# A change to a kernel

A Trainium2 kernel in Tile. Each change is traced through the code before it is run; then its result is given, and at the end why.

## The inputs

From the reference program:

~~~python
D_MODEL = 1024
BATCH = 1
SEQ = 512
DEPTH = 2
GRID_W = 64
CTX_LEN = 256
N_MOD = 9
FFN_HIDDEN = 2816
NORM_EPS = 1e-6
ROPE_THETA = 10000.0
Q_BLOCK = 128
DIFF_HEADS = 4
DIFF_HD = 64
MLA_HEADS = 4
MLA_Q_RANK = 256
MLA_KV_RANK = 128
MLA_NOPE = 128
MLA_ROPE = 64
MLA_V = 128
MLA_SCALE = (MLA_NOPE + MLA_ROPE) ** -0.5
SSD_HEADS = 16
SSD_HD = 64
SSD_INNER = SSD_HEADS * SSD_HD
SSD_GROUPS = 4
SSD_STATE = 128
SSD_CONV = 5
SSD_CHUNK = 128
NA_HEADS = 8
NA_HD = 64
NA_WIN_R = 8
NA_WIN_C = 16
DIFF_W = DIFF_HEADS * 2 * DIFF_HD
MLA_OUT = MLA_HEADS * MLA_V
AB_SIZES = (DIFF_W, DIFF_W, DIFF_W, MLA_Q_RANK, MLA_KV_RANK, MLA_ROPE)
IN_AB = DIFF_W * 3 + MLA_Q_RANK + MLA_KV_RANK + MLA_ROPE
MIX_AB = DIFF_W + MLA_OUT
SSD_CONV_CH = SSD_INNER + 2 * SSD_GROUPS * SSD_STATE
NA_W = NA_HEADS * NA_HD
CD_SIZES = (SSD_INNER, SSD_CONV_CH, 2 * SSD_HEADS, NA_W, NA_W, NA_W)
IN_CD = SSD_INNER + SSD_CONV_CH + 2 * SSD_HEADS + 3 * NA_W
MIX_CD = SSD_INNER + NA_W
~~~

The reference program's inputs, by name, type and shape:

~~~text
x: float32 [1, 512, 1024]
c: float32 [1, 1024]
ctx: float32 [1, 256, 1024]
c_ctx: float32 [1024]
w_mod: float32 [2, 1024, 9216]
b_mod: float32 [2, 9216]
g_ffn1: float32 [2, 1024]
w_ffn1_in: float32 [2, 1024, 5632]
w_ffn1_out: float32 [2, 2816, 1024]
g_mix: float32 [2, 1024]
g_ffn2: float32 [2, 1024]
w_ffn2_in: float32 [2, 1024, 5632]
w_ffn2_out: float32 [2, 2816, 1024]
ab_w_in: float32 [1, 1024, 1984]
ab_lam_q1: float32 [1, 64]
ab_lam_k1: float32 [1, 64]
ab_lam_q2: float32 [1, 64]
ab_lam_k2: float32 [1, 64]
ab_g_subln: float32 [1, 128]
ab_g_q: float32 [1, 256]
ab_w_uq: float32 [1, 256, 768]
ab_g_kv: float32 [1, 128]
ab_w_ukv: float32 [1, 128, 1024]
ab_w_out: float32 [1, 1024, 1024]
cd_w_in: float32 [1, 1024, 4640]
cd_conv_w: float32 [1, 5, 2048]
cd_conv_b: float32 [1, 2048]
cd_dt_bias: float32 [1, 2, 16]
cd_a_log: float32 [1, 2, 16]
cd_d_skip: float32 [1, 2, 16]
cd_g_norm: float32 [1, 1024]
cd_rpb: float32 [1, 8, 15, 31]
cd_w_out: float32 [1, 1536, 1024]
g_final: float32 [1024]
~~~

## The kernel

This version passes the check below. Parts that the changes do not touch are left out, as marked.

~~~python
import math
from contextlib import ExitStack, nullcontext
import numpy as np
import concourse.bass as bass
import concourse.tile as tile
from concourse import mybir
F32 = mybir.dt.float32
F32R = mybir.dt.float32r
BF16 = mybir.dt.bfloat16
AF = mybir.ActivationFunctionType
ALU = mybir.AluOpType
AX = mybir.AxisListType
P = 128
D = 1024
KD = D // P
NX = 512
NC = 256
T = NX + NC
FF = 2816
NFT = FF // P
EPS = 1e-6
GRID_W = 64
SLOT = 774
NU = 39
STREAMS = ((0, 0, NX), (1, NX, NC))
FINE = ((0, 0, 256), (0, 256, 256), (1, NX, NC))
def fine(streams):
    return FINE if len(streams) == 2 else FINE[:2]
class Acc:
    def __init__(self, parts):
        self.parts = parts
    def at(self, m, c0, n):
        for (p0, ap) in self.parts:
            if p0 <= c0 and c0 + n <= p0 + ap.shape[-1]:
                return ap[:m, c0 - p0:c0 - p0 + n]
        raise AssertionError
    def pieces(self, total):
        out = []
        for (p0, ap) in self.parts:
            n = min(ap.shape[-1], total - p0)
            if n > 0:
                out.append((p0, n, ap[:, :n]))
        return out
MLA_SCALE = 192.0 ** -0.5
LAMBDA_INIT = 0.8 - 0.6 * math.exp(0.0)
ROT = [(i + 16) % 32 for i in range(32)]
CONST_COLS = 128 + 256 + 2 + 2
class Hybrid:
    def __init__(self, es, tc, a):
        self.tc, self.nc, self.a = tc, tc.nc, a
        pool = lambda n, b, **k: es.enter_context(tc.tile_pool(name=n, bufs=b, **k))
# ... lines 52 to 65 left out
    def u(self, n=T, dt=F32, name="u"):
        t = self.pu.tile([P, SLOT], dt, tag="u", name=name)
        return t[:, :n]
    def sm(self, n, name, bufs=None, dt=F32):
        k = {} if bufs is None else {"bufs": bufs}
        return self.psm.tile([P, n], dt, tag=f"sm_{name}", name=name, **k)
    def ps(self, name="ps"):
        return self.pps.tile([P, 1024], F32, tag="ps", name=name)
    def pb(self, name="pb"):
        return self.ppb.tile([P, 512], F32, tag="pb", name=name)
    def wraw(self, src):
        n = src.shape[-1]
        r = self.pwr.tile([P, 1024], F32, tag="wr", name="wraw")[:, :n]
        if self.held:
            self.held -= 1
            with self.tc.issue_after(self.gate.ins):
                self.nc.sync.dma_start(r, src)
        else:
            self.nc.sync.dma_start(r, src)
        return r
    def wload(self, src, pool=False):
        nc = self.nc
        n = src.shape[-1]
        r = self.wraw(src)
        H = self.pwh.tile([P, 1024], F32R, tag="wH", name="wH")[:, :n]
        L = self.pwh.tile([P, 1024], F32R, tag="wL", name="wL")[:, :n]
        nc.scalar.copy(H, r)
        (nc.gpsimd if pool else nc.vector).tensor_tensor(L, r, H.bitcast(F32), ALU.subtract)
        return H, L
    def wfeed(self, srcs):
        self.wsrcs.extend(srcs)
    def wahead(self, n):
        while len(self.wq) < n and self.wsrcs:
            self.wq.append(self.wload(self.wsrcs.pop(0)))
    def wtake(self, n):
        self.wahead(n)
        out, self.wq = self.wq[:n], self.wq[n:]
        return out
    def mm3(self, out, l, r, start, stop):
        mm = self.nc.tensor.matmul
        mm(out, l[0], r[0], start=start, stop=False)
        mm(out, l[0], r[1], start=False, stop=False)
        mm(out, l[1], r[0], start=False, stop=stop)
    def acc2(self, name):
        return Acc([(0, self.ps(name))])
    def acc2b(self, name):
        return Acc([(0, self.pb(name)), (NX, self.pb(name))])
    def accs(self, n, name):
        return [self.acc2(name) if i < 2 else self.acc2b(name) for i in range(n)]
    def proj_k(self, blocks, streams, rhs, nk, ready):
        for k in range(nk):
            next(ready)
            for acc, (WH, WL), w0, wk, m in blocks:
                lo = w0 + wk * k
                for (s, c0, n) in streams:
                    self.mm3(acc.at(m, c0, n), (WH[:, lo:lo + m], WL[:, lo:lo + m]),
                             (rhs[0][k][:, c0:c0 + n], rhs[1][k][:, c0:c0 + n]), k == 0, k == nk - 1)
    def proj(self, blocks, streams, rhs, nk, ks=None):
        for (s, c0, n) in streams:
            for k in ks or range(nk):
                for acc, (WH, WL), w0, wk, m in blocks:
                    lo = w0 + wk * k
                    self.mm3(acc.at(m, c0, n), (WH[:, lo:lo + m], WL[:, lo:lo + m]),
                             (rhs[0][k][:, c0:c0 + n], rhs[1][k][:, c0:c0 + n]), k == 0, k == nk - 1)
    def split(self, src, H, L, pool=False):
        nc = self.nc
        nc.scalar.copy(H, src)
        (nc.gpsimd if pool else nc.vector).tensor_tensor(L, src, H.bitcast(F32), ALU.subtract)
    def stacked(self, f, n, key, name):
        nc = self.nc
        S = [self.u(n, F32R, name + "S") for _ in range(2)]
        L = self.u(n, F32R, name + "L")
        for e in range(2):
            r, o = slice(64 * e, 64 * e + 64), slice(64 - 64 * e, 128 - 64 * e)
            nc.scalar.copy(S[e][r], f[r])
            nc.vector.tensor_tensor(L[r], f[r], S[e][r].bitcast(F32), ALU.subtract)
            nc.gpsimd.dma_start(S[e][o], (S[e] if key else L)[r])
        return S, L
    def score2(self, outs, q, k, qs, chunks):
        mm = self.nc.tensor.matmul
        for c0, ks in chunks:
            n = ks.stop - ks.start
            for e, out in outs:
                mm(out[:, c0:c0 + n], q[0][e][:, qs], k[0][e][:, ks], start=True, stop=False)
            for e, out in outs:
                r = slice(64 * e, 64 * e + 64)
                mm(out[:, c0:c0 + n], q[0][e][r, qs], k[1][r, ks], start=False, stop=True)
    def evac_split(self, src, H, L, scale=None):
        nc = self.nc
        if scale is None:
            nc.scalar.copy(H, src)
            nc.vector.tensor_tensor(L, src, H.bitcast(F32), ALU.subtract)
        else:
            nc.scalar.activation(H, src, AF.Identity, scale=scale)
            nc.vector.scalar_tensor_tensor(L, src, scale, H.bitcast(F32), ALU.mult, ALU.subtract)
    def tick(self, n):
        self.due += n
        while self.due >= 1 and self.bg:
            self.due -= 1
            self.bg.pop(0)()
        self.due = min(self.due, 1.0)
    def spawn(self, gen):
        if next(gen, self) is not self:
            self.active.append(gen)
    def step(self):
        stages = list(reversed(self.active))
        for g in stages:
            if next(g, self) is self:
                self.active.remove(g)
            self.fill_some(self.share / len(stages))
    def pipeline(self, items):
        for it in items:
            if callable(it):
                it()
            else:
                if it is not None:
                    self.active.append(it)
                self.step()
        while self.active:
            self.step()
    def fill_until(self, cond):
        while not cond():
            self.credit -= next(self.filler, 0.0)
# ... lines 189 to 201 left out
    def load(self):
        nc, a = self.nc, self.a
        c = self.pc
        self.cst = c.tile([P, CONST_COLS], F32, name="cst")
# ... lines 206 to 210 left out
        self.x = c.tile([P, KD, T], F32, name="x")
        self.bmod = c.tile([P, 2, 9, KD], F32, name="bmod")
        nc.scalar.dma_start(self.bmod, a["bmod"])
        self.gcol = c.tile([P, 7, KD], F32, name="gcol")
        nc.scalar.dma_start(self.gcol, a["gcol"])
        self.neghalf = c.tile([P, 8], F32, name="neghalf")
        nc.gpsimd.memset(self.neghalf, -0.5)
        self.mod = [c.tile([P, 9, KD, 2], F32, name=f"mod{l}") for l in range(2)]
        self.gsc = c.tile([P, 6, KD, 2], F32, name="gsc")
        self.half = c.tile([P, 4, KD, 2], F32, name="half")
    def load_small(self):
        nc, a, c = self.nc, self.a, self.pc
        self.absmall = c.tile([P, 8], F32, name="absmall")
        nc.scalar.dma_start(self.absmall, a["absmall"])
        self.convw = c.tile([P, 16, 6], F32, name="convw")
        nc.scalar.dma_start(self.convw, a["convw"])
        self.rows = c.tile([P, 3, 32], F32, name="rows")
        nc.scalar.dma_start(self.rows, a["cdrows"].unsqueeze(0).to_broadcast((P, 3, 32)))
    def load_x(self):
        for k in range(KD):
            self.nc.sync.dma_start(self.x[:, k], self.a["xT"][:, k])
    def silu_c(self):
        nc, a = self.nc, self.a
        cc = self.sm(KD * 2, "ccol", 1)
        nc.scalar.dma_start(cc, a["ccol"])
        self.sc = self.pc.tile([P, KD, 32], F32, name="sc")
        nc.gpsimd.memset(self.sc, 0.0)
        nc.scalar.activation(self.sc[:, :, 0:2], cc.rearrange("p (k s) -> p k s", s=2), AF.Silu)
    def silu_rows(self):
        nc, a = self.nc, self.a
        self.cb = []
        for s in range(2):
            row = []
            for h in range(2):
                t = self.u(512, name="cb")
                nc.scalar.dma_start(t, a["crow"][s:s + 1, h * 512:(h + 1) * 512].to_broadcast((P, 512)))
                nc.scalar.activation(t, t, AF.Silu)
                row.append(t)
            self.cb.append(row)
    def mod_load(self, dt):
        self.wmod[dt] = []
        for k0, nk in ((0, 3), (3, 3), (6, 2)):
            r = self.u(nk * 256, name="wmod")
            self.gate = self.nc.sync.dma_start(r, self.a["wmodA"][dt][:, k0 * 256:(k0 + nk) * 256])
            self.wmod[dt].append((k0, nk, r))
    def mod_first(self, dt):
        nc = self.nc
        acc = self.pb("modacc")
# ... lines 259 to 271 left out
    def gscale(self, l, which, dt=None):
        sl = slice(0, KD) if dt is None else slice(dt, dt + 1)
        n = sl.stop - sl.start
        gi = which * 2 + l
        ns = 1 if l == 1 and which == 2 else 2
        self.nc.vector.scalar_tensor_tensor(
            self.gsc[:, gi, sl, :ns], self.mod[l][:, 3 * which + 1, sl, :ns], 1.0,
            self.gcol[:, gi, sl].unsqueeze(2).to_broadcast([P, n, ns]), ALU.add, ALU.mult)
    def half_scale(self, l, which):
        i = l * 2 + which
        ns = 1 if l == 1 and which == 1 else 2
        self.nc.vector.tensor_scalar(self.half[:, i, :, :ns], self.mod[l][:, 2 + 6 * which, :, :ns], 0.5, None, ALU.mult)
# ... lines 284 to 287 left out
        acc = self.sm(4, "modp", 4)
# ... lines 289 to 296 left out
    def queue_mods(self, l, js):
        self.silu_rows()
        both = lambda j: l == 0 or j < 5
        for j in js:
            for dt in range(KD):
                self.bg.append(lambda l=l, j=j, dt=dt: self.mod_block(l, j, dt, (0, 1) if both(j) else (0,)))
            if j % 3 == 1:
                self.bg.append(lambda l=l, j=j: self.gscale(l, j // 3))
            elif j in (2, 8):
                self.bg.append(lambda l=l, j=j: self.half_scale(l, j // 6))
# ... lines 307 to 321 left out
    def spread(self, r, n):
        bc = self.pb("bc") if n <= 512 else self.ps("bc")
        for t in range(n // P):
            self.nc.tensor.transpose(bc[:, t * P:(t + 1) * P], r[:, t:t + 1].to_broadcast([P, P]), self.ident)
        return bc[:, :n]
    def norm_begin(self, apart):
        self.acc = self.u(T, name="acc")
        self.sql = self.u(T, name="sql") if apart else None
    def norm_add(self, k, c0, n):
        nc = self.nc
        x, sl = self.x[:, k, c0:c0 + n], slice(c0, c0 + n)
        if k == 0:
            nc.scalar.activation(self.acc[:, sl], x, AF.Square)
        elif k == KD - 1 and self.sql is not None:
            nc.scalar.activation(self.sql[:, sl], x, AF.Square)
        else:
            sq = self.u(n, name="sq")
            nc.scalar.activation(sq, x, AF.Square)
            nc.vector.tensor_tensor(self.acc[:, sl], self.acc[:, sl], sq, ALU.add)
    def norm_next(self, l, which, streams):
        self.nrm = (l, which, fine(streams))
        self.hH = self.hL = None
        self.stats = {}
    def norm_stat(self, ci):
        s, c0, n = self.nrm[2][ci]
        self.stats[ci] = self.rstd((self.acc,) if self.sql is None else (self.acc, self.sql), c0, n, D, EPS)
    def norm_apply(self, ci):
# ... lines 349 to 363 left out
        def scaled(k):
            ts[k] = self.u(n, name="nt")
            nc.vector.scalar_tensor_tensor(ts[k], self.x[:, k, c0:c0 + n], self.gsc[:, gidx, k, s:s + 1], bc, ALU.mult, ALU.mult)
        for k in range(2):
            scaled(k)
        for k in range(KD):
            t, shift = ts.pop(k), self.mod[l][:, shift_j, k, s:s + 1]
            H, L = self.hH[k][:, c0:c0 + n], self.hL[k][:, c0:c0 + n]
# ... lines 372 to 388 left out
    def norm_first(self):
# ... lines 390 to 394 left out
        def scaled(k):
            t = self.u(T, name="nt")
            for (s, c0, n) in STREAMS:
                self.mark = nc.vector.scalar_tensor_tensor(t[:, c0:c0 + n], self.x[:, k, c0:c0 + n], self.gsc[:, 0, k, s:s + 1],
                                                           bc[:, c0:c0 + n], ALU.mult, ALU.mult)
            return t
        def ready():
# ... lines 402 to 405 left out
            for k in range(KD):
# ... lines 407 to 415 left out
                for (s, c0, n) in STREAMS:
                    H = self.hH[k][:, c0:c0 + n]
# ... lines 418 to 421 left out
    def resid(self, acc, d, ch, scal, norm):
        s, c0, n = ch
        xs = self.x[:, d, c0:c0 + n]
        self.nc.vector.scalar_tensor_tensor(xs, acc.at(P, c0, n), scal[:, d, s:s + 1], xs, ALU.mult, ALU.add)
        if norm and n == 256 and d >= KD - 3:
            self.norm_add(d, c0, n)
# ... lines 428 to 459 left out
    def ffn_feed(self, l, which):
        win, wout = self.a[f"win{l}{which}"], self.a[f"wout{l}{which}"]
        f0 = 0
        for nf in (8, 7, 7):
            self.wfeed([win[2 * f0 + j] for j in range(2 * nf)])
            self.wfeed([wout[d][:, f0 * P:(f0 + nf) * P] for d in range(KD)])
            f0 += nf
    def ffn(self, l, which, streams, rate, norm, feed, ready=None):
# ... lines 468 to 471 left out
        for gi, nf in enumerate((8, 7, 7)):
# ... lines 473 to 476 left out
            while i < len(order):
                head = gi == 0 and i == 0
                take = order[i:i + (3 if head else 1)]
                i += len(take)
                if head and ready is not None:
                    next(ready)
                accs = self.accs(len(take), "pgu")
                with self.tc.issue_after(self.mark.ins) if head and ready is not None else nullcontext():
                    blocks = [(acc, w, 0, P, P) for acc, w in zip(accs, self.wtake(len(take)))]
                if not head:
                    self.wahead(1)
                if head and ready is not None:
                    self.proj_k(blocks, streams, (self.hH, self.hL), KD, ready)
                    self.held = 6
# ... lines 491 to 494 left out
                if head:
                    self.wahead(1)
                    if ready is not None:
                        self.queue_mods(0, range(2, 9))
                for acc, (f, half) in zip(accs, take):
                    if half == 0:
                        s = pend[f] = self.u(n, name="sg")
                        for (c0, w, ap) in acc.pieces(n):
                            nc.scalar.activation(s[:, c0:c0 + w], ap, AF.Silu)
                    else:
                        g = pend.pop(f)
                        for (c0, w, ap) in acc.pieces(n):
                            nc.vector.tensor_tensor(g[:, c0:c0 + w], g[:, c0:c0 + w], ap, ALU.mult)
                        H, L = self.u(n, F32R, "gH"), self.u(n, F32R, "gL")
                        self.split(g, H, L, pool=True)
                        gH.append(H)
                        gL.append(L)
                    self.tick(self.rate)
            if gi == 2:
                feed()
            self.out_proj(nf, (gH, gL), streams, self.half[:, 2 * l + which], norm if gi == 2 else None)
            f0 += nf
    def rope(self, acc, dst, scale):
        nc = self.nc
        for (c0, n, ap) in acc.pieces(T):
            nc.scalar.activation(dst[:, c0:c0 + n], ap, AF.Copy, scale=scale)
        rot = self.u(NX, name="rot")
        nc.vector.stream_shuffle(rot, dst[:, :NX], mask=ROT)
        nc.vector.tensor_tensor(rot, rot, self.rsin, ALU.mult)
        nc.vector.tensor_tensor(dst[:, :NX], dst[:, :NX], self.rcos, ALU.mult)
        nc.vector.tensor_tensor(dst[:, :NX], dst[:, :NX], rot, ALU.add)
    def rope_split(self, src, scale, name, put):
        f = self.u(T, name="ropef")
        self.rope(src, f, scale)
        yield
        put(self.stacked(f, T, name == "k", name))
    def softmax_parts(self, ps, cols):
        nc = self.nc
        nm = self.sm(1, "nm")
        nc.vector.tensor_reduce(nm, ps[:, :cols], op=ALU.max, axis=AX.X, negate=True)
        p = self.u(cols, name="p")
        s = self.sm(1, "psum")
        nc.scalar.activation(p, ps[:, :cols], AF.Exp, bias=nm, scale=1.0, accum_out=s)
        r = self.sm(1, "rsum")
        nc.vector.reciprocal(r, s)
        return p, r, s
    def transposes(self, src, n, out):
        for t in range(n):
            self.nc.tensor.transpose(out[:, t * P:(t + 1) * P], src[:, t * P:(t + 1) * P], self.ident)
    def head_values(self, vp, t, out):
        nc = self.nc
        for hd in range(4):
            src = vp[:, hd * P:(hd + 1) * P]
            if (hd + t) % 2:
                nc.vector.tensor_copy(out[hd][:, t], src)
            else:
                nc.scalar.copy(out[hd][:, t], src)
    def key_chunks(self, qt):
        return ((0, NX), (NX, NC)) if qt < 4 else ((NX, NC),)
    def mixer_ab(self):
        nc, a = self.nc, self.a
        h = (self.hH, self.hL)
        rt = self.u(NX, name="rcos")
        nc.sync.dma_start(rt, a["rope"][:, 0])
        self.rcos = rt
        rt = self.u(NX, name="rsin")
        nc.sync.dma_start(rt, a["rope"][:, 1])
        self.rsin = rt
        small = self.absmall
# ... lines 564 to 572 left out
        nlam = self.pc.tile([P, 1], F32, name="nlam")
        nc.vector.scalar_tensor_tensor(nlam, le[:, 1:2], LAMBDA_INIT, le[:, 0:1], ALU.subtract, ALU.subtract)
        def block(i):
            w = self.wtake(1)[0]
            self.wahead(1)
            p = self.acc2("pq")
            self.proj([(p, w, 0, P, P)], STREAMS, h, KD)
            return p
        qk = {}
        def head_block(hd, which, acc=None):
            put = lambda v: qk.__setitem__((hd, which), v)
            acc = block(2 * hd + which) if acc is None else acc
            yield from self.rope_split(acc, 1.0 if which else 0.125, "qk"[which], put)
        cat = [None] * 8
        nc.vector.tensor_scalar(small[:, 4:5], small[:, 0:1], 1.0 - LAMBDA_INIT, None, ALU.mult)
        def to_cat(o, gcol, idx):
            H, L = self.u(T, F32R, "catH"), self.u(T, F32R, "catL")
            for (_, c0, n) in STREAMS:
                pt = self.pb("pt")
                self.transposes(o[:, c0:c0 + n], n // P, pt)
                self.evac_split(pt[:, :n], H[:, c0:c0 + n], L[:, c0:c0 + n], gcol)
            cat[idx] = (H, L)
        def turned(p, n):
            at = self.u(n * P, name="at")
            for t0 in range(0, n, 4):
                m = min(4, n - t0)
                pt = self.pb("pt")
                self.transposes(p[:, t0 * P:], m, pt)
                nc.scalar.copy(at[:, t0 * P:(t0 + m) * P], pt[:, :m * P])
            return at
        def pv(at, kts, v, hd):
            po = self.pb("po")
            for i, kt in enumerate(kts):
                nc.tensor.matmul(po[:, :P], at[:, i * P:(i + 1) * P], v[hd][:, kt],
                                 start=i == 0, stop=i == len(kts) - 1)
            return po[:, :P]
        ods, sss = {}, {}
        def diff(hd, qt):
# ... lines 611 to 615 left out
            kts = range(6) if qt < 4 else range(4, 6)
            n = len(kts)
            off = kts[0] * P
            qs = slice(qt * P, (qt + 1) * P)
# ... lines 620 to 645 left out
        def mla(hd, qt):
# ... lines 647 to 651 left out
            kts = range(6) if qt < 4 else range(4, 6)
            n = len(kts)
            off = kts[0] * P
            qs = slice(qt * P, (qt + 1) * P)
# ... lines 656 to 668 left out
            if qt == 5:
                yield
                to_cat(o, None, 4 + hd)
        half_w = lambda half: lambda d: a["wabo"][d][:, half * 512:(half + 1) * 512]
        half_rhs = lambda half: ([c[0] for c in cat[4 * half:4 * half + 4]], [c[1] for c in cat[4 * half:4 * half + 4]])
        self.wfeed([a["wabqk"][3]] + [a["wabv"][i] for i in range(4)] + [a["wabqk"][i] for i in range(4, 12)]
                   + [a["wuq"][0], a["wukv"], a["wuq"][1]])
        accs = self.accs(3, "pq")
        self.head([(acc, w, 0, P, P) for acc, w in zip(accs, self.wtake(3))])
        items = [head_block(i // 2, i % 2, acc) for i, acc in enumerate(accs)] + [head_block(1, 1)]
        vd = [self.u(T, name="vh").rearrange("p (t e) -> p t e", e=P) for _ in range(4)]
        def values():
# ... lines 681 to 694 left out
            yield
        items.append(values())
        items.append(lambda: self.start_fill(self.ab_fill(h, qk, small, lat)))
        for hd in range(4):
            items.append(lambda s=(2.5, 3.0, 3.0, 4.0)[hd]: self.set_share(s))
            items.append(lambda hd=hd: self.fill_until(lambda: (hd, 1) in qk))
            for qt in range(6):
                items.append(diff(hd, qt))
        items.append(lambda: self.set_share(0.8))
        for hd in range(4):
            items.append(lambda hd=hd: self.fill_until(lambda: len(lat.get("kn", ())) > hd))
            for qt in range(6):
                items.append(mla(hd, qt))
        items.append(lambda: self.fill_some(1000.0))
        self.pipeline(items)
        self.wfeed([half_w(i)(d) for i in range(2) for d in range(KD)])
        self.ffn_feed(0, 1)
        self.out_proj(4, half_rhs(0), STREAMS, self.mod[0][:, 5], None)
        self.out_proj(4, half_rhs(1), STREAMS, self.mod[0][:, 5], (0, 2, STREAMS))
    def start_fill(self, gen):
        self.filler, self.credit = gen, 0.0
    def set_share(self, s):
        self.share = s
    def quanta(self, blocks, streams, rhs, nk, quantum):
        done = 0.0
        for (_, c0, n) in streams:
            for k in range(nk):
                for acc, (WH, WL), w0, wk, m in blocks:
                    lo = w0 + wk * k
                    self.mm3(acc.at(m, c0, n), (WH[:, lo:lo + m], WL[:, lo:lo + m]),
                             (rhs[0][k][:, c0:c0 + n], rhs[1][k][:, c0:c0 + n]), k == 0, k == nk - 1)
                    done += 3 * n / 2400.0
                if done >= quantum:
                    yield done
                    done = 0.0
        if done:
            yield done
    def pieces(self, w, w0, wk, nk, rhs, quantum, evac):
        for (_, c0, n) in STREAMS:
            acc = self.pb("pf")
            done = 0.0
            for k in range(nk):
# ... lines 737 to 739 left out
                done += 3 * n / 2400.0
                if done >= quantum and k < nk - 1:
                    yield done
                    done = 0.0
            evac(c0, n, acc[:, :n])
            yield done
    def rope_x(self, dst):
        nc = self.nc
        rot = self.u(NX, name="rot")
        nc.vector.stream_shuffle(rot, dst[:, :NX], mask=ROT)
        nc.vector.tensor_tensor(rot, rot, self.rsin, ALU.mult)
        nc.vector.tensor_tensor(dst[:, :NX], dst[:, :NX], self.rcos, ALU.mult)
        nc.vector.tensor_tensor(dst[:, :NX], dst[:, :NX], rot, ALU.add)
    def ab_fill(self, h, qk, small, lat):
        nc = self.nc
        def take():
            w = self.wtake(1)[0]
            self.wahead(1)
            return w
        def projected(w, w0, nk, rhs, scale, rope, put, name):
            f = self.u(T, name="pf")
            def evac(c0, n, ap):
                nc.scalar.activation(f[:, c0:c0 + n], ap, AF.Copy, scale=scale)
                if rope and c0 == 0:
                    self.rope_x(f)
            yield from self.pieces(w, w0, P, nk, rhs, 1.2, evac)
            if name is None:
                put(f)
                return
            if name == "kr":
                H, L = self.u(T, F32R, name + "H"), self.u(T, F32R, name + "L")
                self.split(f, H, L)
                put((H, L))
            else:
                put(self.stacked(f, T, name == "k", name))
        for hd in (2, 3):
            for wh in range(2):
                yield from projected(take(), 0, KD, h, 1.0 if wh else 0.125, True,
                                     lambda v, key=(hd, wh): qk.__setitem__(key, v), "qk"[wh])
        raw = []
        for i in range(2):
            yield from projected(take(), 0, KD, h, 1.0, False, raw.append, None)
        def squares(fs):
            acc = self.u(T, name="lacc")
            nc.scalar.activation(acc, fs[0], AF.Square)
            for f in fs[1:]:
                sq = self.u(T, name="lsq")
                nc.scalar.activation(sq, f, AF.Square)
                nc.vector.tensor_tensor(acc, acc, sq, ALU.add)
            return acc
        def scaled(r, fs, gs):
            for (_, c0, n) in STREAMS:
                bc = self.spread(r[:, c0 // P:(c0 + n) // P], n)
                for f, g in zip(fs, gs):
                    nc.vector.scalar_tensor_tensor(f[:, c0:c0 + n], f[:, c0:c0 + n], g, bc, ALU.mult, ALU.mult)
        def parts(fs, key):
            lat[key] = ([], [])
            for f in fs:
                H, L = self.u(T, F32R, "latH"), self.u(T, F32R, "latL")
                self.split(f, H, L)
                lat[key][0].append(H)
                lat[key][1].append(L)
        acc = squares(raw[:2])
        yield from projected(take(), 0, KD, h, 1.0, False, raw.append, None)
        rq = self.rstd((acc,), 0, T, 256, EPS)
        acc = squares(raw[2:])
        kr = projected(take(), 0, KD, h, 1.0, True, lambda v: lat.__setitem__("kr", v), "kr")
        for i in range(2):
            yield next(kr)
# ... lines 809 to 814 left out
        scaled(rk, raw[2:], (small[:, 3:4],))
        yield from kr
        parts(raw[2:], "ckv")
        def evac_to(H, L, scale):
            return lambda c0, n, ap: self.evac_split(ap, H[:, c0:c0 + n], L[:, c0:c0 + n], scale)
        lat.update(qn=[], kn=[], qr=[], v=[self.u(T, name="vh").rearrange("p (t e) -> p t e", e=P) for _ in range(4)])
        wq, wkv, ckv = take(), take(), lat["ckv"]
        for t in range(6):
            vp = self.pb("pvm")
# ... lines 824 to 827 left out
        def query(b):
            H, L = self.u(T, F32R, "qnH"), self.u(T, F32R, "qnL")
            yield from self.pieces(wq, b * 256, P, 2, lat["cq"], 1.2, evac_to(H, L, MLA_SCALE))
            lat["qn"].append((H, L))
        for hd in range(4):
            if hd == 2:
                wq = take()
            yield from query(2 * (hd % 2))
            if hd % 2 == 0:
                yield from projected(wq, 256, 2, lat["cq"], MLA_SCALE, True, lat["qr"].append, "qr")
            H, L = self.u(T, F32R, "knH"), self.u(T, F32R, "knL")
            yield from self.pieces(wkv, hd * P, P, 1, ckv, 1.2, evac_to(H, L, None))
            lat["kn"].append((H, L))
    def mixer_cd(self):
# ... lines 842 to 845 left out
        dsum = self.pc.tile([P, 16], F32, name="dsum")
        nc.vector.tensor_tensor(dsum, rows[:, 2, 0:16], rows[:, 2, 16:32], ALU.add)
        yspill = self.pd.tile([KD, P, NX], F32, name="yspill")
        vspill = self.pd.tile([T, 512], F32, name="vspill")
        csd = self.pd.tile([4, 2, 16, P], F32, name="csd")
# ... lines 851 to 868 left out
        def tcol(t):
            return t * P if t < 4 else 514 + (t - 4) * P
        def tok_transposes(y, name):
            o = self.u(T, name=name)
            for t0, n in ((0, 4), (4, 2)):
                pt = self.pb("ptt")
                for t in range(n):
                    nc.tensor.transpose(pt[:, t * P:(t + 1) * P], y[:, tcol(t0 + t):tcol(t0 + t) + P], self.ident)
                nc.scalar.copy(o[:, t0 * P:(t0 + n) * P], pt[:, :n * P])
            return o
        grp = [{"x": [None, None]} for _ in range(4)]
        def take():
            w = self.wtake(1)[0]
            self.wahead(1)
            return w
        def xbc_done(g, kind, p):
            y = yield from conv(p, {"b": 8 + g, "x0": 2 * g, "x1": 2 * g + 1, "c": 12 + g}[kind], NX if kind == "c" else T, kind)
            if kind == "c":
                grp[g]["cT"] = y
                return
            yield
            o = tok_transposes(y, "tok")
            if kind == "b":
                grp[g]["bT"], grp[g]["b"] = y, o
            else:
                grp[g]["x"][int(kind[1])] = o
        def xbc(g, kind):
            p = self.acc2("pxbc")
            yield from self.quanta([(p, take(), 0, P, P)], STREAMS[:1] if kind == "c" else STREAMS, h, KD, 1.2)
            self.spawn(xbc_done(g, kind, p))
        def xbc_first(kinds):
            accs = self.accs(3, "pxbc")
            self.head([(acc, w, 0, P, P) for acc, w in zip(accs, self.wtake(3))])
            return [xbc_done(0, kind, acc) for kind, acc in zip(kinds, accs)]
        def gate(g):
            pz = self.ps("pz")
            for hf in range(2):
                w = take()
                for kk in range(4):
                    k = hf * 4 + kk
                    for t in range(4):
                        self.mm3(pz[:, t * 256:(t + 1) * 256],
                                 (h[0][k][:, t * P:(t + 1) * P], h[1][k][:, t * P:(t + 1) * P]),
                                 (w[0][:, kk * 256:(kk + 1) * 256], w[1][:, kk * 256:(kk + 1) * 256]),
                                 k == 0 and t % 2 == 0, k == KD - 1 and t % 2 == 1)
                    yield 1.3
            grp[g]["z"] = [self.u(512, name="z") for _ in range(2)]
# ... lines 916 to 922 left out
        tt = self.pc.tile([P, 192], F32, name="dtv")
        dtt = self.pc.tile([P, 192], F32, name="dtt")
        cs = self.pc.tile([P, 2, 6, 16], F32, name="cs")
        ecs = self.pc.tile([P, 2, 6, 16], F32, name="ecs")
        etot = self.pc.tile([P, 2, 6, 16], F32, name="etot")
        wst = self.pc.tile([P, 2, 6, 16], F32, name="wst")
        ldt = self.pc.tile([P, 192], F32, name="ldt")
        ldd = ldt.rearrange("p (t d c) -> p d t c", d=2, c=16)
        dtd = dtt.rearrange("p (t d c) -> p d t c", d=2, c=16)
        def dt_proj():
            p = self.acc2("pdt")
            yield from self.quanta([(p, take(), 0, 32, 32)], STREAMS, h, KD, 1.2)
            self.spawn(steps(p))
        def steps(p):
# ... lines 937 to 962 left out
            ea = self.u(32, name="ea")
            nc.sync.dma_start(ea, a["cdrows"][1:2].to_broadcast((P, 32)))
            nc.scalar.activation(ea, ea, AF.Exp)
            adt = self.u(192, name="adt")
# ... lines 967 to 990 left out
            for dr in range(2):
                nc.vector.tensor_copy(csT[32 * dr:32 * dr + 16], pct[32 * dr:32 * dr + 16, :])
                nc.sync.dma_start(csd[:, dr].rearrange("t h l -> h t l"),
                                  csT[32 * dr:32 * dr + 16].rearrange("h (t l) -> h t l", l=P))
        xcols = [self.x[:, k, NX:T] for k in range(KD)]
# ... lines 996 to 998 left out
        def states(g):
# ... lines 1000 to 1012 left out
            for i in range(5):
                for dr in range(2):
# ... lines 1015 to 1019 left out
                    if i == 0:
                        S = self.u(256, name="S")
                        nc.scalar.copy(S, pst[:, :256])
                    else:
                        S = xcols[4 * dr + ((i - 1) if dr == 0 else (4 - i))]
# ... lines 1025 to 1030 left out
        def chunk(g, t):
# ... lines 1032 to 1038 left out
            E = self.pe.tile([P, 1024], F32, tag="E", name="E")
            E4 = E.rearrange("p (d h l) -> p d h l", d=2, h=4)
            nc.sync.dma_start(E4, csd[t, :, hs(g), :].unsqueeze(0).to_broadcast((P, 2, 4, P)))
            yd = self.u(T, name="yd")
            for b in range(2):
# ... lines 1044 to 1061 left out
                nc.tensor.matmul(po[:, dr * 256:(dr + 1) * 256], cT[:, ts], xcols[4 * dr + t], start=True, stop=True)
            for hh in range(4):
                nc.tensor.matmul(py[:, hh * 64:(hh + 1) * 64], E4[:, 0, hh], xx[hh // 2][:, t, hh % 2],
                                 start=True, stop=True)
            nc.vector.tensor_tensor(yd[:, :512].rearrange("p (d h q) -> p d h q", d=2, h=4),
                                    po.rearrange("p (d h q) -> p d h q", d=2, h=4),
                                    ecs[:, :, t, hs(g)].unsqueeze(3).to_broadcast([P, 2, 4, 64]), ALU.mult)
            y = ytiles[t // 2][:, (t % 2) * 256:(t % 2) * 256 + 256]
            nc.vector.tensor_tensor(yd[:, 512:768], yd[:, 512:768], yd[:, 256:512], ALU.add)
            nc.vector.tensor_tensor(y, py[:, 0:256], yd[:, 0:256], ALU.add)
            nc.vector.tensor_tensor(y, y, yd[:, 512:768], ALU.add)
            nc.vector.tensor_tensor(y, y, grp[g]["z"][t // 2][:, (t % 2) * 256:(t % 2) * 256 + 256], ALU.mult)
            nc.scalar.activation(yd[:, 0:256], y, AF.Square, accum_out=ss[:, t:t + 1])
            if t < 3:
                return
            yield
            v = self.sm(8, "v")[:, :4]
            nc.vector.tensor_scalar(v, ss, 1.0 / 1024, EPS, ALU.mult, ALU.add)
            r = self.sm(8, "r")[:, :4]
            nc.gpsimd.tensor_tensor(r, v, self.neghalf[:, :4], ALU.pow)
            yield
            for i in range(4):
                y = ytiles[i // 2][:, (i % 2) * 256:(i % 2) * 256 + 256]
                nc.vector.scalar_tensor_tensor(y, y, r[:, i:i + 1], gn, ALU.mult, ALU.mult)
            yield
            for b in range(2):
                pt = self.pb("pyt")
                for i in range(4):
                    nc.tensor.transpose(pt[:, i * P:(i + 1) * P],
                                        ytiles[i // 2][:, (i % 2) * 256 + b * P:(i % 2) * 256 + (b + 1) * P], self.ident)
                o = self.u(512, name="yT")
                nc.scalar.copy(o, pt)
                nc.sync.dma_start(yspill[2 * g + b], o)
        vgrid = vspill[0:NX].rearrange("(c r) d -> c r d", r=8)
        nqk, nsp, vpc, orow, oT = {}, {}, {}, {}, [None] * 4
        def na_v(half):
            px = self.ps("pvx")
            pc = self.pb("pvc")
            for hf in range(2):
                w = take()
                for kk in range(4):
                    k = hf * 4 + kk
                    for t in range(6):
                        out = px[:, t * 256:(t + 1) * 256] if t < 4 else pc[:, (t - 4) * 256:(t - 3) * 256]
                        self.mm3(out, (h[0][k][:, t * P:(t + 1) * P], h[1][k][:, t * P:(t + 1) * P]),
                                 (w[0][:, kk * 256:(kk + 1) * 256], w[1][:, kk * 256:(kk + 1) * 256]),
                                 k == 0 and t % 2 == 0, k == KD - 1 and t % 2 == 1)
                    yield 1.92
            cols = slice(half * 256, half * 256 + 256)
            for j in range(3):
                v = self.u(512, name="vn")
                if j % 2:
                    nc.vector.tensor_copy(v, px[:, 512:1024])
                else:
                    nc.scalar.copy(v, pc if j else px[:, 0:512])
                v3 = v.rearrange("p (t d) -> p t d", t=2)
                if j == 2:
                    nc.sync.dma_start(vspill[NX:T, cols].rearrange("(t p) d -> p t d", p=P), v3)
                    continue
                for rr in range(2):
                    nc.sync.dma_start(vgrid[:, 4 * j + rr:4 * j + rr + 3:2, cols], v3[64 * rr:64 * rr + 64])
        def na_load(half):
            for r0, cbs in ((0, (0, 2, 4)), (64, (1, 3, 5)), (384, (6, 8, 9))):
                v = self.u(T, name="vt")
                src = vspill[r0:r0 + 3 * P, half * 256:(half + 1) * 256].rearrange("(t p) d -> p t d", p=P)
                nc.sync.dma_start(v.rearrange("p (t d) -> p t d", t=3), src)
                for i, cb in enumerate(cbs):
                    vpc[(half, cb)] = v[:, i * 256:(i + 1) * 256]
            yield
        def na_proj(i):
            n = T if i % 2 else NX
            acc = self.acc2("pn")
            yield from self.quanta([(acc, take(), 0, P, P)], STREAMS if n > NX else STREAMS[:1], h, KD, 1.2)
            p = acc.parts[0][1]
            f = self.u(n, name="nf")
            to, frm = ("p (c w r) -> p c w r", "p (r c w) -> p c w r") if i % 2 else ("p (c r w) -> p c r w", "p (r c w) -> p c r w")
            nc.scalar.activation(f[:, 0:NX].rearrange(to, c=8, w=8), p[:, 0:NX].rearrange(frm, r=8, w=8), AF.Copy,
                                 scale=1.0 if i % 2 else 0.125)
            if n > NX:
                nc.scalar.copy(f[:, NX:T], p[:, NX:T])
            nqk[i] = f
        def na_split(i):
            nsp[i] = self.stacked(nqk.pop(i), T if i % 2 else NX, i % 2, "n")
            if i % 2:
                hp = i // 2
                nsp[("b", hp)] = [self.u(T, name="rpb") for _ in range(2)]
                for e_ in range(2):
                    nc.sync.dma_start(nsp[("b", hp)][e_], a["rpb"][2 * hp + e_])
            yield
        vkeys = ((0, 2), (1, 3), (3, 5), (4, 6))
        kstart = (0, 64, 192, 256)
        pat = (0, 1, 1, 2)
        def na_unit(hp, gq):
            q, k, bias = nsp[2 * hp], nsp[2 * hp + 1], nsp[("b", hp)]
            sc = self.ps("nsc")
            sc2 = sc.rearrange("p (e k) -> p e k", e=2)
            qs = slice(gq * P, (gq + 1) * P)
            self.score2([(e_, sc2[:, e_]) for e_ in range(2)], q, k, qs, ((0, slice(kstart[gq], kstart[gq] + 256)), (256, slice(NX, T))))
            for e_ in range(2):
                nc.vector.tensor_tensor(sc2[:, e_, 0:256], sc2[:, e_, 0:256], bias[e_][:, pat[gq] * 256:pat[gq] * 256 + 256], ALU.add)
            nm = self.sm(2, "nnm", 4)
            nc.vector.tensor_reduce(nm, sc2, op=ALU.max, axis=AX.X, negate=True)
            s = self.sm(2, "nsum", 4)
            ps = []
            for e_ in range(2):
                p = self.u(512, name="np")
                nc.scalar.activation(p, sc2[:, e_], AF.Exp, bias=nm[:, e_:e_ + 1], scale=1.0, accum_out=s[:, e_:e_ + 1])
                ps.append(p)
            r = self.sm(2, "nrs", 4)
            nc.vector.reciprocal(r, s)
            yield
            ats = []
            for e_ in range(2):
                pt = self.pb("npt")
                self.transposes(ps[e_], 4, pt)
                at = self.u(512, name="nat")
                if e_:
                    nc.vector.tensor_copy(at, pt)
                else:
                    nc.scalar.copy(at, pt)
                ats.append(at)
            yield
            if gq == 0:
                orow[hp] = self.u(512, name="no")
            po = self.pb("npo")
            vk = [vpc[(hp // 2, cb)] for cb in vkeys[gq] + (8, 9)]
            for e_ in range(2):
                nc.tensor.matmul(po[64 * e_:64 * e_ + 64, P:2 * P], r[:, e_:e_ + 1].to_broadcast([P, 64]), self.ident,
                                 start=True, stop=True, tile_position=(0, 64 * e_))
            for i in range(4):
                for e_ in range(2):
                    c0 = (hp % 2) * P + e_ * 64
                    nc.tensor.matmul(po[64 * e_:64 * e_ + 64, :P], vk[i][:, c0:c0 + 64], ats[e_][:, i * P:(i + 1) * P],
                                     start=i == 0, stop=i == 3, tile_position=(0, 64 * e_))
            o = orow[hp]
            nc.scalar.copy(o[:, qs], po[:, P:2 * P])
            nc.vector.tensor_tensor(o[:, qs], po[:, :P], o[:, qs], ALU.mult)
            if gq < 3:
                return
            yield
            H, L = self.u(NX, F32R, "oH"), self.u(NX, F32R, "oL")
            pp = orow[hp].rearrange("p (c r w) -> p r c w", r=8, w=8)
            nat = lambda ap: ap.rearrange("p (r c w) -> p r c w", r=8, w=8)
            nc.scalar.copy(nat(H), pp)
            nc.vector.tensor_tensor(nat(L), pp, nat(H).bitcast(F32), ALU.subtract)
            oT[hp] = (H, L)
        def project_out():
            for half in range(2):
                ys = []
                for b in range(4 * half, 4 * half + 4):
                    f = self.u(NX, name="yld")
                    nc.sync.dma_start(f, yspill[b])
                    H, L = self.u(NX, F32R, "yH"), self.u(NX, F32R, "yL")
                    self.split(f, H, L)
                    ys.append((H, L))
                yield 0.0
                for d in range(KD):
                    acc = Acc([(0, self.pb("po"))])
                    yield from self.quanta([(acc, take(), 0, P, P)], STREAMS[:1], hl(ys), 4, 1.2)
                    self.resid(acc, d, STREAMS[0], self.mod[1][:, 5], False)
        hl = lambda v: ([c[0] for c in v], [c[1] for c in v])
        kinds = ("b", "x0", "x1", "c")
        order = [("dt",), ("c", 0), ("z", 0), ("v", 0)]
        for g in range(1, 4):
            order += [(kind, g) for kind in kinds] + [("z", g)] + ([("v", 1)] if g == 1 else [])
        order += [("n", i) for i in range(8)]
        for o in order:
            kind, g = o[0], o[-1]
            if kind == "dt":
                self.wfeed([a["wdt"]])
            elif kind == "z":
                self.wfeed([a["wz"][g, hf] for hf in range(2)])
            elif kind == "v":
                self.wfeed([a["wnv"][g, hf] for hf in range(2)])
            elif kind == "n":
                self.wfeed([a["wnqk"][g]])
            else:
                self.wfeed([a["wxbc"][{"b": 8 + g, "x0": 2 * g, "x1": 2 * g + 1, "c": 12 + g}[kind]]])
        self.wfeed([a["wcdo1"][d][:, half * 512:(half + 1) * 512] for half in range(2) for d in range(KD)])
        self.wfeed([a["wcdo2"][d] for d in range(KD)])
        self.ffn_feed(1, 1)
        reached, allowed = [], []
        def projections():
            for o in order:
                kind, g = o[0], o[-1]
                while kind == "b" and g not in allowed:
                    yield -1.0
                gen = {"dt": dt_proj, "z": lambda: gate(g), "v": lambda: na_v(g), "n": lambda: na_proj(g)}.get(kind, lambda: xbc(g, kind))
                yield from gen()
                reached.append(o)
            yield from project_out()
        def upto(o):
            return lambda: self.fill_until(lambda: o in reached)
        items = [lambda: self.set_share(6.0)] + xbc_first(("b", "x0", "x1"))
        items.insert(1, lambda: self.start_fill(projections()))
        items += [None] * 5
        budget = (7.7, 5.5, 7.3, 6.0)
        for g in range(4):
            items += [upto(("z", g)), None, None, lambda g=g: self.set_share(budget[g]), states(g), lambda g=g: allowed.append(g + 1)]
            for t in range(4):
                items.append(chunk(g, t))
                if (g, t) == (3, 1):
                    items.append(na_load(0))
                if (g, t) == (3, 2):
                    items += [upto(("n", 1)), na_split(0), na_split(1)]
        items.append(lambda: self.set_share(2.0))
        for hp in range(4):
            for gq in range(4):
                items.append(na_unit(hp, gq))
                if hp < 3 and gq in (1, 2):
                    items += [upto(("n", 2 * hp + 1 + gq)), na_split(2 * hp + 1 + gq)]
                if hp == 1 and gq == 0:
                    items.append(na_load(1))
        items.append(lambda: self.fill_some(1000.0))
        self.pipeline(items)
        self.out_proj(4, hl(oT), STREAMS[:1], self.mod[1][:, 5], (1, 2, STREAMS[:1]))
    def run(self, out):
        a = self.a
        self.out = out
        self.load()
        self.silu_c()
        self.load_x()
        self.load_small()
        for dt in range(3):
            self.mod_load(dt)
        self.norm_begin(True)
        for k in range(KD):
            self.norm_add(k, 0, T)
        ready = self.norm_first()
        self.ffn_feed(0, 0)
        self.ffn(0, 0, STREAMS, 1.0, (0, 1, STREAMS), lambda: self.wfeed([a["wabqk"][i] for i in range(3)]), ready)
        self.mixer_ab()
        self.queue_mods(1, range(0, 5))
        self.ffn(0, 1, STREAMS, 0.7, (1, 0, STREAMS), lambda: self.ffn_feed(1, 0))
        self.queue_mods(1, range(5, 9))
        self.ffn(1, 0, STREAMS, 0.6, (1, 1, STREAMS), lambda: self.wfeed([a["wxbc"][i] for i in (8, 0, 1)]))
        self.mixer_cd()
        self.ffn(1, 1, STREAMS[:1], 0, (None, None, STREAMS[:1]), lambda: None)
        self.norm_apply(1)
def _consts():
    c = np.zeros((P, CONST_COLS), np.float32)
    c[:, 0:128] = np.eye(P)
    i = np.arange(P)
    c[:, 128:256] = i[:, None] <= i[None, :]
    c[:, 256:384] = i[:, None] >= i[None, :]
    for g in range(4):
        for s in range(2):
            c[32 * g + s, 384 + s] = 1.0
    c[:, 386:388] = 1.0
    return c
def _rope():
    t = np.arange(NX)
    row = (t // GRID_W).astype(np.float32)
    col = (t % GRID_W).astype(np.float32)
    nf = 16
    freqs = (np.float32(10000.0) ** (-np.arange(nf, dtype=np.float32) / np.float32(nf))).astype(np.float32)
    ar, ac = row[:, None] * freqs, col[:, None] * freqs
    ang = np.concatenate([ar, ar, ac, ac], axis=-1).astype(np.float32)
    cos, sin = np.cos(ang), np.sin(ang)
    sign = np.where((np.arange(64) % 32) < 16, -1.0, 1.0).astype(np.float32)
    tab = np.stack([cos.T, (sin * sign).T], axis=1)
    return np.ascontiguousarray(np.concatenate([tab, tab], axis=0).astype(np.float32))
# ... lines 1324 to 1340 left out
def _layout(i):
    f = lambda v: np.ascontiguousarray(v)
    i = {k: np.asarray(v) for k, v in i.items()}
    o = {}
    xa = np.concatenate([i["x"][0], i["ctx"][0]], 0)
# ... lines 1346 to 1397 left out
def hybrid_kernel(tc, args, out):
    with ExitStack() as es:
        Hybrid(es, tc, args).run(out)
def kernel(**inputs):
    import concourse.bacc as _bacc
    from concourse.bass_utils import run_bass_kernel_spmd as _run
    arrays = _layout(inputs)
    nc = _bacc.Bacc("TRN2", target_bir_lowering=False, num_devices=1)
    args, feed = {}, {}
    for name, v in arrays.items():
        feed[f"in_{name}"] = v
        args[name] = nc.dram_tensor(f"in_{name}", v.shape, mybir.dt.from_np(v.dtype), kind="ExternalInput").ap()
    out = nc.dram_tensor("out_y", (P, KD, NX), F32, kind="ExternalOutput").ap()
# ... lines 1411 to 1416 left out
~~~

## The check

Each version is built for the chip and then run in the instruction-level simulator with its race detector on. The run must end, and the outputs must be finite and agree with the reference within bounds. A version can fail by a data race, a semaphore race, a deadlock, NaN or inf, wrong values, a read of memory that it has not written, or a refusal by the build. The simulator fills memory that was never written with NaN and refuses most reads of bytes that still belong to an earlier tile. Tile gives a tile its slot at its first write; tiles of one tag take their slots in the order in which the code first writes them, while other ready work may be reordered; a deadlock over slots is found when the kernel is built.

## Change 1, to the kernel above

~~~diff
--- before.py
+++ after.py
@@ -1092,6 +1092,7 @@
                 o = self.u(512, name="yT")
                 nc.scalar.copy(o, pt)
                 nc.sync.dma_start(yspill[2 * g + b], o)
+                spilled.append(2 * g + b)
         vgrid = vspill[0:NX].rearrange("(c r) d -> c r d", r=8)
         nqk, nsp, vpc, orow, oT = {}, {}, {}, {}, [None] * 4
         def na_v(half):
@@ -1206,18 +1207,26 @@
             nc.vector.tensor_tensor(nat(L), pp, nat(H).bitcast(F32), ALU.subtract)
             oT[hp] = (H, L)
         def project_out():
+            ys = [None] * 8
+            def fetch(b):
+                f = self.u(NX, name="yld")
+                nc.sync.dma_start(f, yspill[b])
+                H, L = self.u(NX, F32R, "yH"), self.u(NX, F32R, "yL")
+                self.split(f, H, L)
+                ys[b] = (H, L)
+            left = list(range(8))
             for half in range(2):
-                ys = []
-                for b in range(4 * half, 4 * half + 4):
-                    f = self.u(NX, name="yld")
-                    nc.sync.dma_start(f, yspill[b])
-                    H, L = self.u(NX, F32R, "yH"), self.u(NX, F32R, "yL")
-                    self.split(f, H, L)
-                    ys.append((H, L))
-                yield 0.0
+                while len(left) > 4 - 4 * half:
+                    while left[0] not in spilled:
+                        yield -1.0
+                    fetch(left.pop(0))
+                if not half:
+                    yield 0.0
                 for d in range(KD):
+                    if d >= 1 and left and left[0] in spilled:
+                        fetch(left.pop(0))
                     acc = Acc([(0, self.pb("po"))])
-                    yield from self.quanta([(acc, take(), 0, P, P)], STREAMS[:1], hl(ys), 4, 1.2)
+                    yield from self.quanta([(acc, take(), 0, P, P)], STREAMS[:1], hl(ys[4 * half:4 * half + 4]), 4, 1.2)
                     self.resid(acc, d, STREAMS[0], self.mod[1][:, 5], False)
         hl = lambda v: ([c[0] for c in v], [c[1] for c in v])
         kinds = ("b", "x0", "x1", "c")
@@ -1240,7 +1249,7 @@
         self.wfeed([a["wcdo1"][d][:, half * 512:(half + 1) * 512] for half in range(2) for d in range(KD)])
         self.wfeed([a["wcdo2"][d] for d in range(KD)])
         self.ffn_feed(1, 1)
-        reached, allowed = [], []
+        reached, allowed, spilled = [], [], []
         def projections():
             for o in order:
                 kind, g = o[0], o[-1]
@@ -1264,7 +1273,7 @@
                     items.append(na_load(0))
                 if (g, t) == (3, 2):
                     items += [upto(("n", 1)), na_split(0), na_split(1)]
-        items.append(lambda: self.set_share(2.0))
+        items.append(lambda: self.set_share(1.85))
         for hp in range(4):
             for gq in range(4):
                 items.append(na_unit(hp, gq))
~~~

### Trace

1. The diff, hunk by hunk.
 - `chunk` gains `spilled.append(2 * g + b)` after the store to `yspill[2 * g + b]`. It is Python state only.
 - `project_out` is rewritten. `ys` becomes an 8-entry list, `fetch(b)` holds the old load and split, and `left` counts 0..7. Tag "u" is touched (39 slots if `NU` is its count; the pool line is left out), as is the order of DRAM reads of `yspill`.
 - `hl(ys)` becomes `hl(ys[4 * half:4 * half + 4])`.
 - `reached, allowed` gains `spilled`.
 - `set_share(2.0)` becomes 1.85. This moves where filler instructions fall in code order.

2. Names. `spilled` is bound in `mixer_cd` after `chunk` and `project_out` are defined, but both are generators. They first run inside `self.pipeline(items)`, below the binding. `hl` is likewise bound before use. `fetch` reaches `ys` by closure and assigns `ys[b]`, an item, so no `nonlocal` is needed. No name error arises.

3. Loop of `project_out`, half 0. `left` has 8 entries and the bound is `4 - 4 * half` = 4. Trips fetch 0, 1, 2, 3 and stop at length 4. `yield 0.0` follows. At d = 0 the test `d >= 1` is false. At d = 1, if 4 is in `spilled`, b = 4 is fetched; d = 2, 3, 4 would take 5, 6, 7 when available. At d = 7 `left` may be empty, and `left and left[0]` short-circuits. The matmuls use `ys[0:4]`, all filled.

4. Half 1. The bound is 0, so whatever remains is fetched, and `while left[0] not in spilled` runs only with `left` non-empty. `ys[4:8]` is then full before `hl` reads it, and no `None` reaches `quanta`. `left` is empty, so nothing is fetched again. The order 4..7 matches `wcdo1[d][:, 512:1024]`, whose weight rows pair with blocks 4..7 as before.

5. Weights. `take()` is called once per d per half, 16 times. The feed is `for half in range(2) for d in range(KD)`, also 16 and in the same order. The count agrees, and `fetch` takes no weight.

6. Can a fetch read `yspill[b]` before it is written? The append stands after `nc.sync.dma_start(yspill[2 * g + b], o)`, and every fetch tests membership first. So each load follows its store in code order. `yspill` is a tile of `self.pd`, so the read-after-write gets its wait from dependency tracking. The Trainium skill says that two DMAs on one queue are not ordered and that a completion semaphore is needed; that tracked dependency supplies it. The explicit guard even removes the reliance on timing for b = 6, 7. It closes.

7. Can `yield -1.0` spin for ever? `fill_until` loops with `self.credit -= next(self.filler, 0.0)` and no stop on -1.0. Its calls in this mixer wait for ("z", g) or ("n", i). `project_out` starts only after the loop over `order` has appended them all, so no `fill_until` is waiting while `project_out` yields -1.0. The same value is already yielded by `projections` for a disallowed "b". `fill_some` is left out. The final `fill_some(1000.0)` is after all 16 `na_unit` items, and `chunk(3, 3)` entered `active` before them. Its shown yields after `if t < 3` number three, so it ends long before. No spin is shown.

8. Operands in `fetch`. `self.u(NX, ...)` is 512 columns of a 774-column slot. The load is on `nc.sync`, the split is a ScalarE copy to F32R and a VectorE subtract in SBUF. These are the old instructions moved. They read `f` only after the load writes it.

9. PSUM. `pb("po")` is still taken once per d, after the fetch, and closed by `resid`. The fetch uses no PSUM. The group flags in `quanta` still start at k == 0 and stop at k == 3.

10. Slots of "u" are the serious question. Old: at most 8 H/L tiles plus a transient `yld`. New: up to 16, because 4..7 can be held while 0..3 await d = 7. Can this exceed 39 in code order, so that the build finds a cycle?

11. Counting NA residents. For hp 0 after `na_split(3)`: splits 3 + 3 + 2 for each of two pairs give 16; `nqk` 4..7 gives 4; `vpc` gives 3; p or at gives about 2; `orow` gives 1. Total 26. With 12 prefetched tiles that is 38; with 16 it is 42. For hp 1 after `na_split(5)`: 16 + 2 + 6 + 2 + 1 + 2 (`oT`) = 29; with 8 it is 37, with 16 it is 45. So the result depends on where the filler stands.

12. Where the filler stands. A d block costs 4 * 3 * 512 / 2400 = 2.56, so a half costs 20.5. The "n" projections cost 4 * 5.12 + 4 * 7.68 = 51.2. After ("z", 3) the two `None` steps at 7.3 and about eight steps at 6.0 give about 62, so by this estimate `project_out` starts before the first NA unit with around 11 already spent. The remaining 9.5 of half 0 at 1.85 per step takes about five steps, near the end of hp 0.

13. Blocks 4 and 5 (group 2) can be fetched early, giving 12 tiles. Blocks 6 and 7 need the tail of `chunk(3, 3)`, which finishes several NA steps in. By then `na_unit(0, 3)` has its scores emitted or close, which releases the 8 tiles of pair 0: about 18 to 22 residents plus 16, roughly 34 to 38. Half 0 then ends and 8 tiles go before `na_load(1)` and the second pair's splits. So this path fits, narrowly.

14. Correction to the strength of step 13: the yields in `chunk`, `states` and `fill_some` are left out, and so are the chunk's own residents. A shift of a few steps puts 16 tiles next to 26 or 29 residents and the slots run out. The printed lines do not prove that shift, nor exclude it.

15. Share 1.85. Over 23 NA steps (16 units, 6 splits, 1 load) it gives 42.6, against 41 for all of `project_out`. The rest is drained by `fill_some(1000.0)`. It alters placement only, not values.

16. Residual. `resid` accumulates into `self.x[:, d, 0:512]` in the same order. `xcols` lie at NX:T, so an early `resid` does not touch the state columns.

17. Weighing. Data order, indices, weights and names close. The riskiest new access is the held `ys[4..7]` in tag "u" during half 0; the `left[0] in spilled` test, which delays 6 and 7, is what limits it. A slot deadlock at build is the one real alternative. The forecast is a pass, with little margin.

Verdict before the run: it passes the check (chance of passing: 57 in 100).

### Result

The version passed the check.

## Why change 1 passed

A near version produced NaN or inf:

~~~text
NonfiniteError: yspill_18491 has 65536 nan elements, 100%
~~~

From that version to this one:

~~~diff
--- before.py
+++ after.py
@@ -1093,4 +1093,5 @@
                 nc.scalar.copy(o, pt)
                 nc.sync.dma_start(yspill[2 * g + b], o)
+                spilled.append(2 * g + b)
         vgrid = vspill[0:NX].rearrange("(c r) d -> c r d", r=8)
         nqk, nsp, vpc, orow, oT = {}, {}, {}, {}, [None] * 4
@@ -1214,11 +1215,15 @@
                 self.split(f, H, L)
                 ys[b] = (H, L)
-            for b in range(4):
-                fetch(b)
-            yield 0.0
+            left = list(range(8))
             for half in range(2):
+                while len(left) > 4 - 4 * half:
+                    while left[0] not in spilled:
+                        yield -1.0
+                    fetch(left.pop(0))
+                if not half:
+                    yield 0.0
                 for d in range(KD):
-                    if not half and d >= 1:
-                        fetch(4 + d - 1) if d < 1 + 4 else None
+                    if d >= 1 and left and left[0] in spilled:
+                        fetch(left.pop(0))
                     acc = Acc([(0, self.pb("po"))])
                     yield from self.quanta([(acc, take(), 0, P, P)], STREAMS[:1], hl(ys[4 * half:4 * half + 4]), 4, 1.2)
@@ -1245,5 +1250,5 @@
         self.wfeed([a["wcdo2"][d] for d in range(KD)])
         self.ffn_feed(1, 1)
-        reached, allowed = [], []
+        reached, allowed, spilled = [], [], []
         def projections():
             for o in order:
@@ -1269,5 +1274,5 @@
                 if (g, t) == (3, 2):
                     items += [upto(("n", 1)), na_split(0), na_split(1)]
-        items.append(lambda: self.set_share(2.3))
+        items.append(lambda: self.set_share(1.85))
         for hp in range(4):
             for gq in range(4):
~~~

The load of `yspill[b]` could most easily have broken. `chunk(3, 3)` stores blocks 6 and 7 only after its later yields, while `project_out` runs ahead as filler. Tile takes dependencies in the order the code issues accesses, so a load issued before its store gets no wait on that store. The inner `while left[0] not in spilled: yield -1.0` and the test `left and left[0] in spilled` put every fetch after `spilled.append(2 * g + b)`, which follows the store.

The near version had `fetch(4 + d - 1)` at d = 1 to 4 of half 0 with no test, at share 2.3. Its message reports 65536 NaN elements, 100%: 128 * 512, exactly one `yspill` block, not yet written when it was read. The block is not named; likely 6, the first fetched of group 3. Share 1.85 also delays the filler, but whether it alone would suffice is not run.

The kernel before the change had no guard: it fetched blocks 4 to 7 only after all eight d blocks of half 0, and that lateness protected it. The deciding rule, the simulator's NaN fill of unwritten memory, comes from the check and the message. The code supplies the order.

On a chip. No chip run of this version is shown, and a pass in the simulator leaves that open.

The trace in hindsight. Step 6 decided it: each fetch tests membership, and the append follows the store. Step 13 is false in one place: half 0 ending "before `na_load(1)` and the second pair's splits". `na_split(2)` and `na_split(3)` are items within hp 0, and step 11 already counts two pairs as resident there; the next splits to come are the third pair's, 4 and 5. The other counts recompute: 26 and 29 residents, 51.2, 62.6, 20.5, 42.6. Steps 12 to 14 rested on the left-out `fill_some` and yields of `chunk`. The pass settles that "u" does not deadlock at this share; the margin stays unknown, as does any other share (not run).

To carry over. When loads from a DRAM tile are prefetched earlier from a filler generator, check that each load is issued in code after the store to the same block, by an explicit guard and not by pacing.
